# A change to a kernel

A Trainium2 kernel in raw Bass. Each change is traced through the code before it is run; then its result is given, and at the end why.

## The inputs

From the reference program:

~~~python
D_MODEL = 1024
BATCH = 1
SEQ = 256
DEPTH = 1
DEC_BATCH = 8
DEC_SEQ = 8
PAST_LEN = 2048
PAGE_SIZE = 128
MIX_WIDTH = D_MODEL
LRU_WIDTH = MIX_WIDTH // 2
SGU_WIDTH = MIX_WIDTH - LRU_WIDTH
HEAD_DIM = 64
LRU_HEADS = LRU_WIDTH // HEAD_DIM
SGU_HEADS = SGU_WIDTH // HEAD_DIM
N_OUT_GROUPS = MIX_WIDTH // HEAD_DIM
CHUNK = 128
CONV_WIDTH = 4
LRU_C = 8.0
IN_COLS = 2 * LRU_WIDTH + 2 * SGU_WIDTH
N_EXPERTS = 64
TOP_K = 8
EXPERT_DIM = D_MODEL // 4
SHARED_DIM = D_MODEL // 4
ROUTED_SCALE = 2.5
EPS = 1e-6
kernel_name = 'hymba_style_rglru_sgu_moe_adaln_step'
~~~

The reference program's inputs, by name, type and shape:

~~~text
x_prompt: float32 [1, 256, 1024]
x_sample: float32 [8, 8, 1024]
c_prompt: float32 [1, 1024]
c_sample: float32 [8, 1024]
state_lru_h: float32 [1, 8, 512]
state_conv: float32 [1, 8, 3, 512]
ada_w: float32 [1, 1024, 6144]
ada_b: float32 [1, 6144]
norm_mix_g: float32 [1, 1024]
norm_ffn_g: float32 [1, 1024]
w_in: float32 [1, 1024, 2048]
conv_w: float32 [1, 4, 512]
conv_b: float32 [1, 512]
gate_r_w: float32 [1, 8, 64, 64]
gate_r_b: float32 [1, 512]
gate_i_w: float32 [1, 8, 64, 64]
gate_i_b: float32 [1, 512]
lru_lambda: float32 [1, 512]
sgu_norm_g: float32 [1, 512]
sgu_w: float32 [1, 8, 128, 128]
sgu_b: float32 [1, 8, 128]
out_norm_g: float32 [1, 1024]
w_out: float32 [1, 1024, 1024]
router_w: float32 [1, 1024, 64]
router_bias: float32 [1, 64]
exp_w_gate: float32 [1, 64, 1024, 256]
exp_w_up: float32 [1, 64, 1024, 256]
exp_w_down: float32 [1, 64, 256, 1024]
shared_w_gate: float32 [1, 1024, 256]
shared_w_up: float32 [1, 1024, 256]
shared_w_down: float32 [1, 256, 1024]
final_norm_g: float32 [1024]
~~~

## The kernel

This version passes the check below. Parts that the changes do not touch are left out, as marked.

~~~python
from contextlib import ExitStack
import concourse.bass as bass
from concourse import mybir
F32 = mybir.dt.float32
U32 = mybir.dt.uint32
BF16 = mybir.dt.bfloat16
I32 = mybir.dt.int32
ALU = mybir.AluOpType
ACT = mybir.ActivationFunctionType
AX = mybir.AxisListType.X
P = 128
D = 1024
KT = D // P
NPR = 256
NB, NT = 8, 8
T = NPR + NB * NT
TILES = [(0, 128), (128, 128), (256, 64)]
# ... lines 18 to 20 left out
NE = 64
FE = 256
NSEQ = 9
EPS = 1e-6
HALF = D // 2
OOB = 2 * D
SLOTS = 4
U = 8
# ... lines 29 to 34 stand in the diff
SS = NT + CW - 1
def build(nc, io):
    with ExitStack() as ctx:
# ... lines 38 to 46 left out
        gu = [sb(f"gu{s}", [P, KT, 512]) for s in range(SLOTS)]
        guf = [g[:, :, :].rearrange("p k n -> p (k n)") for g in gu]
        dn = sb("dn", [P, SLOTS, 2 * D])
        x = sb("x", [P, 3, D])
        xn = sb("xn", [P, 3, D])
        xT = sb("xT", [P, KT, T])
        mb = sb("mb", [P, 2, 2, D])
        gmod = sb("gmod", [P, 2, D])
        gn = sb("gn", [P, D])
        sh = sb("sh", [P, 3, D])
        et = sb("et", [P, 7296])
        ident = sb("ident", [P, P])
# ... lines 59 to 66 left out
        iota_s = sb("iota_s", [P, 256])
# ... lines 68 to 70 left out
        ranks = iota_s[:, 224:232]
        sel = iota_s[0:8, 160:224]
        gnT, bsT = gbT[:, 0:8], gbT[:, 8:16]
        tokc = sb("tokc", [P, 3])
# ... lines 75 to 98 left out
        shf = sh[:, :, :].rearrange("p t n -> p (t n)")
# ... lines 100 to 105 left out
        xnf = xn[:, :, :].rearrange("p t n -> p (t n)")
# ... lines 107 to 115 left out
        up = part(512)
        hid_f = part(512)
# ... lines 118 to 124 stand in the diff
        wo_hi = hid_f[0:64, :]
        sqy = et[:, 3072:4096]
        assert o[0] <= 7296
        mbf = mb[:, :, :, :].rearrange("p a b n -> p (a b n)")
        score = mbf[:, 0:192].rearrange("p (t e) -> p t e", t=3)
        biased = mbf[:, 192:384].rearrange("p (t e) -> p t e", t=3)
        rest = mbf[:, 384:576].rearrange("p (t e) -> p t e", t=3)
        mask = mbf[:, 576:768].rearrange("p (t e) -> p t e", t=3)
        pos = mbf[:, 768:960].rearrange("p (t e) -> p t e", t=3)
        top = mbf[:, 960:984].rearrange("p (t e) -> p t e", t=3)
        cmax = mbf[:, 984:985]
        rsc = mbf[:, 988:991]
# ... lines 137 to 148 stand in the diff
            ld_router acc_zeroed zero_ready csilu tp_ready tp_evac mod_ready mod_evac sumsq sumsq_v rs_in rstd_ready
            modT_ready mix_coef mix_s mix_v mix_a gm_wrote gm_in fm_scaled fm_wrote fm_in gf_wrote gf_in up_moved wo_moved xn_done
# ... lines 151 to 160 stand in the diff
        ld_dn = [sem(f"ld_dn{i}") for i in range(SLOTS)]
        ld_shared_gu, ld_shared_dn = sem("ld_shared_gu"), sem("ld_shared_dn")
        gathered = [sem(f"gathered{i}") for i in range(XB)]
        gathered2 = [sem(f"gathered2_{i}") for i in range(XB)]
        scattered = [sem("scattered0"), sem("scattered1")]
# ... lines 166 to 178 left out
        SH_NO = NP
        E_NO = NP + 1
        SH_SLOT = SH_NO % SLOTS
# ... lines 182 to 190 left out
                return s["prj_ready"], prj_no[[("xa", CT - 1), ("ga", CT - 1), ("u", 2), ("v", 2)][j]] + 1
            return s["wout_ready"], 5
# ... lines 193 to 199 stand in the diff
                  + [f"z{t}{h}" for t in range(3) for h in range(2)] + ["pos"]):
            TP[n] = len(TP)
# ... lines 202 to 216 left out
        lam = chT[:, :, 39]
        sp = [small[:, 16 + 4 * n:20 + 4 * n] for n in range(8)]
# ... lines 219 to 228 stand in the diff
            sync.dma_start(crow[0:1, :], io["c_prompt"]).then_inc(s["ld_c"], 16)
            sync.dma_start(crow[1:NSEQ, :], io["c_sample"]).then_inc(s["ld_c"], 16)
            sync.dma_start(x[:, 0:2, :], io["x_prompt"][0].rearrange("(t p) n -> p t n", p=P)).then_inc(s["ld_x"], 16)
            sync.dma_start(x[0:64, 2, :], io["x_sample"].rearrange("b t n -> (b t) n")).then_inc(s["ld_x"], 16)
            for n, (kind, j) in enumerate(PIECES):
                if n == 6:
                    sync.dma_start(wnat, io["sgu_w"][0].rearrange("g p q -> p g q")).then_inc(s["ld_sgu"], 16)
                if n == 9:
                    sync.dma_start(vg_row, io["sgu_norm_g"].to_broadcast([P, W])).then_inc(s["ld_rows"], 16)
                    sync.dma_start(og_row, io["out_norm_g"][:, W:2 * W].to_broadcast([P, W])).then_inc(s["ld_rows"], 16)
                if n == 14:
                    sync.wait_ge(s["zero_ready"], 1)
                    for b in range(2):
                        sync.dma_start(acc_rows[b].rearrange("(p a) n -> p a n", p=P),
                                       gn[:, 0:HALF].rearrange("p (o n) -> p o n", o=1).to_broadcast([P, 5, HALF])).then_inc(s["acc_zeroed"], 16)
                if n == 12:
                    sync.dma_start(wrt[:, :, :], io["router_w"][0].rearrange("(p k) e -> p k e", k=KT)).then_inc(s["ld_router"], 16)
                    sync.dma_start(rbias[:, :], io["router_bias"].to_broadcast([P, NE])).then_inc(s["ld_router"], 16)
                if n >= SLOTS:
                    sync.wait_ge(*used(n - SLOTS))
                if kind == "mix":
                    sync.dma_start(guf[n % SLOTS].rearrange("p (k n) -> p k n", k=2), mix_p[:, 2 * j:2 * j + 2, 0:2 * D]).then_inc(ld_piece[n % SLOTS], 16)
                elif (kind, j) == ("in", 0):
                    sync.dma_start(gu[n % SLOTS][:, 0:4, :], win_p[0][:, 0:4, :]).then_inc(ld_piece[n % SLOTS], 16)
                    sync.dma_start(gu[n % SLOTS][:, 4:KT, :], win_p[0][:, 4:KT, :]).then_inc(s["ld_in0"], 16)
# ... lines 254 to 261 stand in the diff
                               io[name][0].rearrange("(p k) f -> p k f", k=KT)).then_inc(ld_shared_gu, 16)
            def load_gu(r, i, u):
                g = r * NE + i * U + u
                if isinstance(g, int) and g < SLOTS:
                    sync.wait_ge(*used(E_NO + g - SLOTS))
                else:
                    sync.wait_ge(s["gu_done"], g - (SLOTS - 1))
                e = i * U + u
                sync.dma_start(guf[gslot(u)][:, 0:KT * FE], eg[e]).then_inc(ld_gu[gslot(u)], 16)
# ... lines 271 to 279 stand in the diff
                return (i, u - 1) if u else (i - 1, U - 1)
            for u in range(3):
# ... lines 282 to 302 stand in the diff
                with sync.If(most > r * ROUND):
                    for u in range(U):
                        load_gu(r, 0, u)
                        if u:
                            load_dn(r, 0, u - 1)
                    with sync.Fori(1, NE // U) as i:
                        for u in range(U):
                            load_gu(r, i, u)
                            load_dn(r, *back(i, u))
                    load_dn(r, NE // U - 1, U - 1)
                    if r + 1 < ROUNDS:
# ... lines 314 to 320 stand in the diff
            for turn, t in enumerate(FIN_ORDER):
                t0, n = TILES[t]
                sync.wait_ge(s["out_done"], turn + 1)
                dst = io["y_prompt"][0, t0:t0 + n, :] if t < 2 else io["y_sample"].rearrange("b t n -> (b t) n")
                sync.dma_start(dst, xn[0:n, t, :]).then_inc(s["fin_step"], 16)
            sync.wait_ge(s["fin_step"], 48)
            sync.wait_ge(s["out_small"], 64)
            sync.wait_ge(s["v_out"], 16)
        @block.gpsimd
        def _(pool):
# ... lines 331 to 377 left out
            pool.dma_start(io["h_prompt"].rearrange("o b n -> (o b) n"), hrow[0:1, :]).then_inc(s["out_small"], 16)
            pool.dma_start(io["h_sample"].rearrange("o b n -> (o b) n"), hrow[1:9, :]).then_inc(s["out_small"], 16)
            pool.dma_start(io["conv_prompt"].rearrange("o b j n -> (o b j) n"), hrow[9:12, :]).then_inc(s["out_small"], 16)
            pool.dma_start(io["conv_sample"].rearrange("o b j n -> (o b j) n"), hrow[12:36, :]).then_inc(s["out_small"], 16)
            pool.wait_ge(s["mix_free"], 1)
            pool.memset(et[:, 0:2048], 0.0).then_inc(s["xg_zero"], 1)
            for t, (t0, n) in enumerate(TILES):
                pool.wait_ge(s["xn_ready"], t + 1)
                pool.dma_start(xn_rows[t0:t0 + n, :], xn[0:n, t, :]).then_inc(s["tok_written"], 16)
            pool.wait_ge(s["gf_wrote"], 64)
# ... lines 388 to 400 stand in the diff
                e = r * NE + i * U + u
                full = is_full(r, i, u)
                pool.wait_ge(s["idx_ready"], e + 1)
                if not (isinstance(e, int) and e < XB):
# ... lines 405 to 415 left out
            def scatter(r, i, u):
# ... lines 417 to 422 left out
                pool.indirect_dma_start(acc_rows[u % 2], bass.IndirectOffsetOnAxis(ap=idx[:, u, 0:1], axis=0),
                                        yo[:, u % 2, 0, :], None, bounds_check=2 * T - 1, oob_is_err=False,
                                        compute_op=ALU.add).then_inc(scattered[u % 2], 16)
                pool.wait_ge(s["y1_evac"], e + 1)
                pool.sem_inc(s["pool_go"], 1)
                with pool.If(full):
                    pool.indirect_dma_start(acc_rows[u % 2], bass.IndirectOffsetOnAxis(ap=idx[:, u, 1:2], axis=0),
                                            yo[:, u % 2, 1, :], None, bounds_check=2 * T - 1, oob_is_err=False,
                                            compute_op=ALU.add).then_inc(scattered[u % 2], 16)
                with pool.Else():
                    pool.dma_start(skipped[:, U + u:U + u + 1], halfc[0:1, :]).then_inc(scattered[u % 2], 16)
            def body(r, i, first=False, last=False):
# ... lines 435 to 451 stand in the diff
                body(r, NE // U - 1, last=True)
                scatter(r, NE // U - 1, U - 1)
            def scatters_landed(r):
                for b in range(2):
                    pool.wait_ge(scattered[b], 16 * NE * (r + 1))
# ... lines 457 to 468 left out
        def _(act):
            nl = [0]
            def link(ins):
                nl[0] += 1
                ins.then_inc(act_link, 1)
                act.wait_ge(act_link, nl[0])
# ... lines 475 to 499 left out
            def xT_back(name, t):
                t0, n = TILES[t]
# ... lines 502 to 579 left out
            for t, (t0, n) in enumerate(TILES):
                act.activation(score[0:n, t, :], bank[7][0:n, t * NE:(t + 1) * NE], ACT.Sigmoid).then_inc(s["sc_done"], 1)
            def shared_act(t):
                n = TILES[t][1]
                act.wait_ge(s["sh_ready"], t + 1)
                if t == 2:
                    act.wait_ge(s["tok_written"], 48)
                    act.activation(up_s, bank[4 + t][64:P, 0:FE], ACT.Copy).then_inc(s["up_moved"], 1)
                if t:
                    act.wait_ge(s["sh_hid"], t)
# ... lines 590 to 601 stand in the diff
            def gates(r, i, u):
                e = r * NE + i * U + u
                act.wait_ge(s["gu_done"], e + 1)
                if not (isinstance(e, int) and e == 0):
                    act.wait_ge(s["hid_ready"], e)
                act.activation(sg[0:64, :], bank[u % 2][0:64, :], ACT.Silu).then_inc(s["sg_evac"], 1)
                act.activation(up[0:64, :], bank[u % 2][64:P, :], ACT.Copy).then_inc(s["up_evac"], 1)
            def y1(r, i, u):
                e = r * NE + i * U + u
                act.wait_ge(s["y_ready"], e + 1)
                if not (isinstance(e, int) and e < 2):
# ... lines 613 to 656 stand in the diff
                    body(r, i)
                body(r, NE // U - 1, last=True)
# ... lines 659 to 674 left out
        def _(pe):
# ... lines 676 to 715 left out
            def tile_product(b, t, w, width, ks=range(KT)):
                t0, n = TILES[t]
                for k in ks:
                    if t < 2:
                        mm = pe.matmul(b[:, 0:width], xT[:, k, t0:t0 + n], w[:, k, :], start=(k == 0), stop=(k == KT - 1))
                    else:
                        for c in range(2):
                            mm = pe.matmul(b[64 * c:64 * c + 64, 0:width // 2], xT[:, k, t0:t0 + n],
                                           w[:, k, c * width // 2:(c + 1) * width // 2], start=(k == 0), stop=(k == KT - 1))
                return mm
# ... lines 726 to 741 left out
            def turn(name, done, t):
                t0, n = TILES[t]
# ... lines 744 to 819 left out
            def wout(t, ks):
                t0, n = TILES[t]
# ... lines 822 to 852 left out
            for c in range(CT):
                mm = pe.transpose(b[0:36, c * P:(c + 1) * P], hc[:, c, :], ident[:, :])
            mm.then_inc(s["tp_ready"], 1)
# ... lines 856 to 863 stand in the diff
                    mm = pe.matmul(bank[7][0:n, t * NE:(t + 1) * NE], xT[:, k, t0:t0 + n], wrt[:, k, :], start=(k == 0), stop=(k == KT - 1))
                mm.then_inc(s["logit_done"], 1)
# ... lines 866 to 871 left out
            tile_product(bank[4], 0, gu[SH_SLOT], 2 * FE, range(4, KT)).then_inc(s["sh_ready"], 1)
# ... lines 873 to 880 left out
            b = tp_wait("pos")
            for t, (t0, n) in enumerate(TILES):
                for q in range(t + 1):
                    m = TILES[q][1]
                    mm = pe.matmul(b[0:n, t * NE:(t + 1) * NE], (upper if q == t else ones)[0:m, 0:n], mask[0:m, q, :],
                                   start=(q == 0), stop=(q == t))
            for q in range(3):
                m = TILES[q][1]
# ... lines 889 to 909 stand in the diff
                pe.wait_ge(gathered2[u % XB], 4 * (e - u % XB) + 16)
                if isinstance(e, int) and e == 0:
                    pe.wait_ge(s["sc_done"], 3)
# ... lines 913 to 940 left out
                blocks(0).then_inc(s["gu_done"], 1)
            def turn_h(r, i, u, full):
# ... lines 943 to 949 stand in the diff
                    for j in range(2):
                        mm = pe.transpose(bank[4][:, (2 * b + j) * 64:(2 * b + j + 1) * 64], hid[0:64, b, j, :], ident[0:64, 0:64])
# ... lines 952 to 955 left out
            def down(r, i, u, full):
                e = r * NE + i * U + u
# ... lines 958 to 964 stand in the diff
                def blocks(b):
                    for j in range(2):
                        for c in range(2):
                            mm = pe.matmul(bank[5 + b][64 * c:64 * c + 64, :], hT[:, b, j, :],
                                           dn[:, dslot(u), j * D + c * HALF:j * D + (c + 1) * HALF], start=(j == 0), stop=(j == 1))
# ... lines 970 to 975 left out
            def body(r, i, first=False, last=False):
                now = is_full(r, i, 0)
# ... lines 978 to 1031 stand in the diff
                    body(r, i)
                before = body(r, NE // U - 1, last=True)
# ... lines 1034 to 1044 left out
        def _(dve):
            nl = [0]
            def link(ins):
                nl[0] += 1
                ins.then_inc(dve_link, 1)
                dve.wait_ge(dve_link, nl[0])
# ... lines 1051 to 1149 left out
            for k in range(CW):
                for c in range(CT):
                    for dst, src in ((xc[:, c, 0:NPR], xap[:, c, k:k + NPR]), (xcs[:, c], xas[:, c, :, k:k + NT])):
# ... lines 1153 to 1155 left out
                        else:
                            ins = dve.scalar_tensor_tensor(dst, src, wk, dst, ALU.mult, ALU.add)
# ... lines 1158 to 1168 left out
            dve.tensor_tensor(dd, aa, aa, ALU.mult).then_inc(s["lru_asq"], 1)
# ... lines 1170 to 1307 left out
            dve.tensor_tensor(gpart, score, over_e(rsc[:, 0:3]), ALU.mult).then_inc(s["route_step"], 1)
            link(dve.tensor_tensor_scan(rank.rearrange("p t e -> p (t e)"), restart.rearrange("p t e -> p (t e)"),
                                        mask.rearrange("p t e -> p (t e)"), 0.0, ALU.mult, ALU.add))
            dve.tensor_tensor(rank, rank, mask, ALU.mult).then_inc(s["route_step"], 1)
            b = tp_get("pos")
            for t, (t0, n) in enumerate(TILES):
                dve.tensor_copy(pos[0:n, t, :], b[0:n, t * NE:(t + 1) * NE]).then_inc(s["route_step"], 1)
            dve.wait_ge(s["route_step"], 13)
            def counts():
                link(dve.tensor_reduce(cmax, b[:, 3 * NE:4 * NE], AX, ALU.max))
                link(dve.tensor_copy(cnt_i[:, NE:NE + 1], cmax))
                dve.tensor_copy(cnt_i[:, 0:NE], b[:, 3 * NE:4 * NE]).then_inc(s["tp_evac"], 1)
                dve.wait_ge(s["tp_evac"], TP["pos"] + 1)
                dve.memset(spare, 0.0).then_inc(s["flags"], 1)
# ... lines 1322 to 1327 stand in the diff
                                  (bank[4 + t][0:n, FE:2 * FE] if t < 2 else up_s).rearrange("t (p j) -> t p j", j=2), ALU.mult).then_inc(s["sh_hid"], 1)
            def shared_turned(t):
                n = TILES[t][1]
# ... lines 1331 to 1357 stand in the diff
            def xt0(r, i, u):
                dve.wait_ge(s["xt_ready"], r * NE + i * U + u + 1)
                dve.tensor_copy(xt[:, 0].rearrange("p k h n -> p (k h n)"), bank[2][:, :]).then_inc(s["xt0_evac"], 1)
# ... lines 1361 to 1371 left out
                dve.tensor_copy(hT.rearrange("p b j n -> p (b j n)"), bank[4][:, 0:256]).then_inc(s["ht_evac"], 1)
            def y0(r, i, u):
                e = r * NE + i * U + u
# ... lines 1375 to 1421 stand in the diff
                ht(r, NE // U - 1, U - 1)
                y0(r, NE // U - 1, U - 1)
            def out(t):
                n = TILES[t][1]
                turn = FIN_ORDER.index(t)
                dve.wait_ge(s["fin_rs"], 2 * turn + 1)
                dve.tensor_scalar(frs[0:n, t:t + 1], fss[0:n, t:t + 1], 1.0 / D, EPS, ALU.mult, ALU.add).then_inc(s["rs_in"], 1)
                dve.wait_ge(s["rs_in"], 4 + 2 * turn + 1)
                dve.reciprocal(frs[0:n, t:t + 1], frs[0:n, t:t + 1]).then_inc(s["rs_in"], 1)
                dve.wait_ge(s["fin_rs"], 2 * turn + 2)
                dve.scalar_tensor_tensor(xn[0:n, t, :], xn[0:n, t, :], frs[0:n, t:t + 1], gn[0:n, :], ALU.mult, ALU.mult).then_inc(s["out_done"], 1)
# ... lines 1433 to 1447 left out
                dve.tensor_tensor(w, w, sh[0:n, t, :], ALU.add).then_inc(s["fin_sq"], 1)
                dve.wait_ge(s["fin_sq"], 3 * t + 1)
                dve.tensor_tensor(w, w, gmod[0:n, t // 2, :], ALU.mult).then_inc(s["fin_sq"], 1)
                dve.wait_ge(s["fin_sq"], 3 * t + 2)
                dve.tensor_tensor(w, w, x[0:n, t, :], ALU.add).then_inc(s["fin_sq"], 1)
# ... lines 1453 to 1461 left out
def kernel(**inputs):
# ... lines 1463 to 1466 left out
    arrays, io = {}, {}
    for name in _INS:
        a = np.ascontiguousarray(inputs[name])
        arrays[f"in_{name}"] = a
        io[name] = nc.dram_tensor(f"in_{name}", a.shape, mybir.dt.from_np(a.dtype), kind="ExternalInput").ap()
    for name, shape in _OUTS:
        io[name] = nc.dram_tensor(f"out_{name}", shape, F32, kind="ExternalOutput").ap()
# ... lines 1474 to 1476 left out
~~~

## The check

Each version is built for the chip and then run in the instruction-level simulator with its race detector on. The run must end, and the outputs must be finite and agree with the reference within bounds. A version can fail by a data race, a semaphore race, a deadlock, NaN or inf, wrong values, a read of memory that it has not written, or a refusal by the build. The simulator fills memory that was never written with NaN and refuses most reads of bytes that still belong to an earlier tile.

## Change 1, to the kernel above

~~~diff
--- before.py
+++ after.py
@@ -29,6 +29,7 @@
 XB = 4
 TOP = 8
 AHEAD = 3
+FIRST = 4
 ROUND = 128
 ROUNDS = -(-T // ROUND)
 SEG = NPR + CW - 1
@@ -118,7 +119,7 @@
         hid = hid_f.rearrange("p (s j f) -> p s j f", s=2, j=2)
         hT = part(256).rearrange("p (s j n) -> p s j n", s=2, j=2)
         yo = part(2048).rearrange("p (a s n) -> p a s n", a=2, s=2)
-        shid = et[:, o[0] - 768:o[0]].rearrange("p (t f) -> p t f", t=3)
+        shid = gn[:, 0:3 * FE].rearrange("p (t f) -> p t f", t=3)
         shT = et[:, o[0]:o[0] + 256].rearrange("p (j n) -> p j n", j=2)
         sgs = et[:, 5120:5376]
         up_s = xnf[0:64, 2 * D:2 * D + FE]
@@ -137,12 +138,16 @@
         rank = mbf[:, 1024:1216].rearrange("p (t e) -> p t e", t=3)
         restart = mbf[:, 1216:1408].rearrange("p (t e) -> p t e", t=3)
         gpart = mbf[:, 1408:1600].rearrange("p (t e) -> p t e", t=3)
-        KH = TOP // 2
+        BATCHES = ((0, 3), (3, 6), (6, 8))
+        xTf = xT[:, :, :].rearrange("p k t -> p (k t)")
         mk = mbf[:, 1600:3136].rearrange("p (k t e) -> p k t e", k=TOP, t=3)
         posk = mbf[:, 3136:3160].rearrange("p (k t) -> p k t", k=TOP)
-        prod = xnf[:, 2 * D + FE:3 * D].rearrange("p (k t e) -> p k t e", k=KH, t=3)
-        mv = et[:, 2048:5120].rearrange("p (k t e c) -> p k t e c", k=TOP, t=3, c=2)
+        mvd = mbf[:, 3160:3160 + 6 * FIRST].rearrange("p (t e c) -> p t e c", t=3, c=2)
+        prod = xnf[:, 2 * D + FE:2 * D + FE + 576].rearrange("p (k t e) -> p k t e", k=3, t=3)
+        mv = xTf[:, 0:2304].rearrange("p (b k t e c) -> p b k t e c", b=2, k=3, t=3, c=2)
         oh = shf.rearrange("p (k t n) -> p k t n", k=TOP, t=3)
+        ohd = oh[:, TOP - FIRST:TOP]
+        shw = shf[:, 0:2 * D]
         tt = mbf[:, 3840:4096].rearrange("p (e b c) -> p e b c", b=2, c=2)
         bank = [ctx.enter_context(nc.psum_tensor(f"bank{b}", [P, 512], F32)) for b in range(8)]
         names = """v_out consts consts_v cT_zero blk_zero ld_c ld_x ld_ch ld_adam ld_adab ld_gb ld_in0 sel_in ld_gnf gnf_zero mix_used ld_rg ld_sgu ld_wsn ld_rows
@@ -151,10 +156,10 @@
             xn_ready xn_free prj_ready prj_evac conv_step conv_done softp softp_exp expd lru_den lru_sqrt lru_h
             ya_sq gms_eps gms_sqrt ya_done msk gv_sq v_rs v_sqrt v_done yb_step yb_sqrt out_small wout_ready x2_done
             x2_sq rs2_in rs2 sc_done route_step routed logit_done mask_done tok_written sh_ready sh_act sh_hid
-            sh_down_ready sh_evac xg_zero adab_zero  lru_asq iota_in table_in h_ready
+            sh_down_ready xg_zero adab_zero  lru_asq iota_in h_ready
             h_evac gelu_half idx_ready xt_ready xt0_evac xt1_evac
             gu_done sg_evac up_evac hid_ready ht_ready ht_evac y_ready y0_evac y1_evac pool_go pad_set pos_shifted
-            flags fin_step mk_done mv_tok mv_gate oh_done tb_mm tt_done pre_done fin_sq fin_rs out_done gn_fin hc_done mix_free""".split()
+            flags fin_step mk_done mv_tok mv_gate oh_done tb_mm tt_done ohd_done dl_mm pre_done fin_sq fin_rs out_done gn_fin hc_done mix_free""".split()
         s = {n: sem(n) for n in names}
         ld_piece = [sem(f"ld_piece{i}") for i in range(SLOTS)]
         ld_gu = [sem(f"ld_gu{i}") for i in range(SLOTS)]
@@ -193,7 +198,7 @@
         def gslot(u):
             return (E_NO + u) % SLOTS
         def dslot(u):
-            return (1 + u) % SLOTS
+            return u % SLOTS
         TP = {}
         for n in (["c", "gb", "bs"] + [f"x{t}{h}" for t in range(3) for h in range(2)] + ["ch", "w0", "w1", "ws"]
                   + [f"g{c}" for c in range(CT)] + ["s0", "s1", "s2", "y0", "y1", "y2", "hc"]
@@ -219,10 +224,10 @@
         fss = small[:, 52:55]
         frs = small[:, 55:58]
         skipped = small[0:1, 24:24 + 2 * U]
-        def over_k(ap):
-            return ap.rearrange("p (o t) e -> p o t e", o=1).to_broadcast([P, KH, 3, NE])
-        def over_e(ap):
-            return ap.rearrange("p (t o) -> p t o", o=1).to_broadcast([P, 3, NE])
+        def over_k(ap, n):
+            return ap.rearrange("p (o t) e -> p o t e", o=1).to_broadcast([P, n, 3, NE])
+        def over_e(ap, n=NE):
+            return ap.rearrange("p (t o) -> p t o", o=1).to_broadcast([P, 3, n])
         block = ctx.enter_context(nc.Block())
         @block.sync
         def _(sync):
@@ -254,8 +259,6 @@
                 else:
                     src = {"ada": ada_p, "in": win_p, "out": wout_p}[kind][j]
                     sync.dma_start(gu[n % SLOTS][:, :, :], src).then_inc(ld_piece[n % SLOTS], 16)
-            sync.wait_ge(s["acc_zeroed"], 32)
-            sync.dma_start(gn[:, :], io["final_norm_g"].rearrange("(o n) -> o n", o=1).to_broadcast([P, D])).then_inc(s["gn_fin"], 16)
             sync.wait_ge(*used(SH_NO - SLOTS))
             for c, name in enumerate(("shared_w_gate", "shared_w_up")):
                 sync.dma_start(gu[SH_SLOT][:, :, c * FE:(c + 1) * FE],
@@ -271,9 +274,7 @@
                 sync.dma_start(guf[gslot(u)][:, KT * FE:2 * KT * FE], eu[e]).then_inc(ld_gu[gslot(u)], 16)
             def load_dn(r, i, u):
                 g = r * NE + i * U + u
-                if isinstance(g, int) and g == SLOTS - 1:
-                    sync.wait_ge(s["sh_down_ready"], 5)
-                elif not (isinstance(g, int) and g < SLOTS):
+                if not (isinstance(g, int) and g < SLOTS):
                     sync.wait_ge(s["y_ready"], g - (SLOTS - 1))
                 sync.dma_start(dn[:, dslot(u), :], ed[i * U + u]).then_inc(ld_dn[dslot(u)], 16)
             def back(i, u):
@@ -282,21 +283,23 @@
                 load_gu(0, 0, u)
             sync.wait_ge(s["ya_done"], CT)
             sync.wait_ge(s["mix_free"], 1)
-            sync.dma_start(dn[:, 0, :], io["shared_w_down"][0].rearrange("(p j) n -> p (j n)", j=2)).then_inc(ld_shared_dn, 16)
-            for u in range(2):
+            for u in range(3):
                 load_dn(0, 0, u)
             load_gu(0, 0, 3)
-            load_dn(0, 0, 2)
+            load_dn(0, 0, 3)
             load_gu(0, 0, 4)
+            sync.wait_ge(s["tb_mm"], TOP)
+            sync.dma_start(shw, io["shared_w_down"][0].rearrange("(p j) n -> p (j n)", j=2)).then_inc(ld_shared_dn, 16)
             for u in range(5, U):
                 load_gu(0, 0, u)
-                load_dn(0, 0, u - 2)
-            load_dn(0, 0, U - 2)
+                load_dn(0, 0, u - 1)
             with sync.Fori(1, NE // U) as i:
                 for u in range(U):
                     load_gu(0, i, u)
                     load_dn(0, *back(i, u))
             load_dn(0, NE // U - 1, U - 1)
+            sync.wait_ge(s["h_ready"], 3)
+            sync.dma_start(gn[:, :], io["final_norm_g"].rearrange("(o n) -> o n", o=1).to_broadcast([P, D])).then_inc(s["gn_fin"], 16)
             sync.wait_ge(s["flags"], 1)
             most = sync.value_load(cnt_i[0:1, NE:NE + 1], min_val=0, max_val=T)
             def more_rounds(r):
@@ -314,7 +317,7 @@
                         more_rounds(r + 1)
             more_rounds(1)
             sync.wait_ge(s["routed"], 1)
-            sync.wait_ge(s["pre_done"], 3)
+            sync.wait_ge(s["pre_done"], 6)
             for t, (t0, n) in enumerate(TILES):
                 for b, dst in ((0, xn), (1, sh)):
                     sync.dma_start(dst[0:n, t, :], acc_rows[b][2 * t0:2 * (t0 + n), :].rearrange("(p h) n -> p (h n)", h=2)).then_inc(acc_back[t], 16)
@@ -388,13 +391,14 @@
             get_mods(5, gmod[:, 0, :], gmod[0:64, 1, :], "gf_in")
             pool.iota(iota_s[:, 0:P].rearrange("p (a g b) -> p a g b", a=4, g=8), allow_small_or_imprecise_dtypes=True,
                       pattern=[[32, 4], [1, 8], [8, 4]], base=0, channel_multiplier=0).then_inc(s["iota_in"], 1)
-            def moving(r):
-                if r:
-                    for b in range(2):
-                        pool.wait_ge(scattered[b], 16 * NE * r)
-                for h in range(2):
-                    pool.wait_ge(s["mk_done"], 2 * r + h + 1)
-                    pool.tensor_tensor(mv[:, KH * h:KH * h + KH, :, :, 1], mk[:, KH * h:KH * h + KH], over_k(gpart), ALU.mult).then_inc(s["mv_gate"], 1)
+            def moving(r, h):
+                a, b = BATCHES[h]
+                pool.wait_ge(s["mk_done"], 3 * r + h + 1)
+                if h == 0 and r == 0:
+                    pool.wait_ge(s["sh_ready"], 3)
+                if h == 2:
+                    pool.wait_ge(s["tb_mm"], TOP * r + 3)
+                pool.tensor_tensor(mv[:, h % 2, 0:b - a, :, :, 1], mk[:, a:b], over_k(gpart, b - a), ALU.mult).then_inc(s["mv_gate"], 1)
             def is_full(r, i, u):
                 return pool.value_load(cnt_i[0:1, bass.ds(i * U + u, 1)], min_val=0, max_val=T) > (r * ROUND + 64)
             def gather(r, i, u):
@@ -435,17 +439,24 @@
                 for u in range(U):
                     if not (last and u >= U - AHEAD):
                         gather(r, i + (u + AHEAD) // U, (u + AHEAD) % U)
+                    if first and r == 0 and u == 0:
+                        moving(0, 2)
                     if not (first and u == 0):
                         scatter(r, i if u else i - 1, (u - 1) % U)
             def rounds(r):
-                moving(r)
-                if r == 0:
+                if r:
+                    for h in range(3):
+                        moving(r, h)
+                else:
                     pool.wait_ge(s["flags"], 1)
                     pool.wait_ge(s["tok_written"], 48)
                     pool.wait_ge(s["xg_zero"], 1)
                     pool.wait_ge(s["acc_zeroed"], 32)
                 for u in range(AHEAD):
                     gather(r, 0, u)
+                if r == 0:
+                    moving(0, 0)
+                    moving(0, 1)
                 body(r, 0, first=True)
                 with pool.Fori(1, NE // U - 1) as i:
                     body(r, i)
@@ -590,12 +601,6 @@
                 act.activation(sgs[0:n, :], bank[4 + t][0:n, 0:FE], ACT.Silu).then_inc(s["sh_act"], 1)
             act.wait_ge(s["gf_wrote"], 64)
             shared_act(0)
-            def shared_out(t):
-                n = TILES[t][1]
-                for c in range(2):
-                    act.wait_ge(s["sh_down_ready"], min(2 * t + c, 4) + 1)
-                    b = bank[5 + c][:, :] if t < 2 else bank[5][64 * c:64 * c + 64, :]
-                    act.activation(sh[0:n, t, c * HALF:(c + 1) * HALF], b, ACT.Copy).then_inc(s["sh_evac"], 1)
             def xt1(r, i, u):
                 act.wait_ge(s["xt_ready"], r * NE + i * U + u + 1)
                 act.activation(xt[:, 1].rearrange("p k h n -> p (k h n)"), bank[3][:, :], ACT.Copy).then_inc(s["xt1_evac"], 1)
@@ -613,44 +618,55 @@
                     act.wait_ge(scattered[u % 2], 16 * (e - u % 2))
                 else:
                     act.wait_ge(s["sh_hid"], 3)
-                    act.wait_ge(s["h_ready"], 3)
                 act.activation(yo[:, u % 2, 1, :], bank[6][:, :], ACT.Copy, scale=tt[:, bass.ds(i * U + u, 1), 1, 1]).then_inc(s["y1_evac"], 1)
             def body(r, i, first=False, last=False):
                 for u in range(U):
                     gates(r, i, u)
                     if first and r == 0 and u == 0:
-                        shared_out(1)
-                        shared_out(2)
+                        moving_tokens(0, 2)
                     if not (last and u == U - 1):
                         xt1(r, i + (u + 1) // U, (u + 1) % U)
+                    if first and r == 0 and u == 0:
+                        spread_table(0)
                     if not (first and u == 0):
                         y1(r, i if u else i - 1, (u - 1) % U)
             def moving_tokens(r, h):
-                if r and h == 0:
-                    for b in range(2):
-                        act.wait_ge(scattered[b], 16 * NE * r)
-                act.wait_ge(s["mk_done"], 2 * r + h + 1)
+                a, b = BATCHES[h]
+                act.wait_ge(s["mk_done"], 3 * r + h + 1)
+                if h == 0 and r == 0:
+                    act.wait_ge(s["sh_ready"], 3)
+                if h == 2:
+                    act.wait_ge(s["tb_mm"], TOP * r + 3)
                 for t in range(3):
-                    act.activation(mv[:, KH * h:KH * h + KH, t, :, 0], mk[:, KH * h:KH * h + KH, t, :], ACT.Copy, scale=tokc[:, t:t + 1]).then_inc(s["mv_tok"], 1)
+                    act.activation(mv[:, h % 2, 0:b - a, t, :, 0], mk[:, a:b, t, :], ACT.Copy, scale=tokc[:, t:t + 1]).then_inc(s["mv_tok"], 1)
+            def spread_first():
+                act.wait_ge(s["dl_mm"], FIRST)
+                for b in range(2):
+                    for h in range(2):
+                        act.activation(tt[64 * h:64 * h + 64, 0:FIRST, b, :],
+                                       bank[7][64 * b:64 * b + 64, 256:256 + 2 * FIRST].rearrange("p (e c) -> p e c", c=2),
+                                       ACT.Copy).then_inc(s["tt_done"], 1)
             def spread_table(r):
                 act.wait_ge(s["tb_mm"], TOP * (r + 1))
+                e0 = FIRST if r == 0 else 0
                 if r:
                     act.wait_ge(s["y0_evac"], NE * r)
                 for b in range(2):
                     for h in range(2):
-                        act.activation(tt[64 * h:64 * h + 64, :, b, :], bank[7][64 * b:64 * b + 64, 0:2 * NE].rearrange("p (e c) -> p e c", c=2),
+                        act.activation(tt[64 * h:64 * h + 64, e0:NE, b, :], bank[7][64 * b:64 * b + 64, 2 * e0:2 * NE].rearrange("p (e c) -> p e c", c=2),
                                        ACT.Copy).then_inc(s["tt_done"], 1)
-                act.wait_ge(s["tt_done"], 4 * (r + 1))
+                act.wait_ge(s["tt_done"], 4 * (r + 2))
             def rounds(r):
-                moving_tokens(r, 0)
-                if r == 0:
+                if r:
+                    for h in range(3):
+                        moving_tokens(r, h)
+                    spread_table(r)
+                else:
+                    spread_first()
                     shared_act(1)
-                moving_tokens(r, 1)
-                if r == 0:
+                    moving_tokens(0, 0)
+                    moving_tokens(0, 1)
                     shared_act(2)
-                spread_table(r)
-                if r == 0:
-                    shared_out(0)
                 xt1(r, 0, 0)
                 body(r, 0, first=True)
                 with act.Fori(1, NE // U - 1) as i:
@@ -856,8 +872,6 @@
             wout(1, range(4, KT))
             turn("z", "xn_ready", 0)
             wout(2, range(4, KT))
-            def shared_gu(t):
-                tile_product(bank[4 + t], t, gu[SH_SLOT], 2 * FE).then_inc(s["sh_ready"], 1)
             def logits(t):
                 t0, n = TILES[t]
                 for k in range(KT):
@@ -889,21 +903,28 @@
                 mm = pe.matmul(b[:, 3 * NE:4 * NE], ones[0:m, :], mask[0:m, q, :], start=(q == 0), stop=(q == 2))
             mm.then_inc(s["tp_ready"], 1)
             tile_product(bank[5], 1, gu[SH_SLOT], 2 * FE, range(5, KT)).then_inc(s["sh_ready"], 1)
-            def table(r):
-                for k in range(TOP):
-                    n = r * TOP + k
-                    if k % KH == 0:
-                        pe.wait_ge(s["mv_tok"], 6 * r + 3 * (k // KH + 1))
-                        pe.wait_ge(s["mv_gate"], 2 * r + k // KH + 1)
-                    pe.wait_ge(s["oh_done"], n + 1)
-                    if n == 0:
-                        pe.wait_ge(s["sc_done"], 3)
-                    elif k == 0:
-                        pe.wait_ge(s["tt_done"], 4 * r)
+            def table(r, h):
+                a, b = BATCHES[h]
+                pe.wait_ge(s["mv_tok"], 9 * r + 3 * (h + 1))
+                pe.wait_ge(s["mv_gate"], 3 * r + h + 1)
+                for k in range(a, b):
+                    pe.wait_ge(s["oh_done"], r * TOP + k + 1)
+                    if k == 0:
+                        pe.wait_ge(s["tt_done"], 4 * (r + 1))
+                        if r:
+                            pe.wait_ge(s["pre_done"], 6)
                     for t, (t0, m) in enumerate(TILES):
-                        mm = pe.matmul(bank[7][:, 0:2 * NE], oh[0:m, k, t, :], mv[0:m, k, t].rearrange("p e c -> p (e c)"),
+                        mm = pe.matmul(bank[7][:, 0:2 * NE], oh[0:m, k, t, :], mv[0:m, h % 2, k - a, t].rearrange("p e c -> p (e c)"),
                                        start=(k == 0 and t == 0), stop=(k == TOP - 1 and t == 2))
                     mm.then_inc(s["tb_mm"], 1)
+            def lists():
+                pe.wait_ge(s["route_step"], 15)
+                pe.wait_ge(s["sc_done"], 3)
+                for e in range(FIRST):
+                    pe.wait_ge(s["ohd_done"], e + 1)
+                    for t, (t0, m) in enumerate(TILES):
+                        mm = pe.matmul(bank[7][:, 256 + 2 * e:258 + 2 * e], ohd[0:m, e, t, :], mvd[0:m, t, e, :], start=(t == 0), stop=(t == 2))
+                    mm.then_inc(s["dl_mm"], 1)
             def turn_x(r, i, u, full):
                 e = r * NE + i * U + u
                 pe.wait_ge(gathered[u % XB], 4 * (e - u % XB) + 16)
@@ -943,7 +964,7 @@
                 e = r * NE + i * U + u
                 pe.wait_ge(s["hid_ready"], e + 1)
                 if isinstance(e, int) and e == 0:
-                    pe.wait_ge(s["h_evac"], 3)
+                    pe.wait_ge(s["sh_hid"], 3)
                 else:
                     pe.wait_ge(s["ht_evac"], e)
                 def half(b):
@@ -958,7 +979,7 @@
                 pe.wait_ge(ld_dn[dslot(u)], 4 * (e - u % SLOTS) + 16)
                 pe.wait_ge(s["ht_evac"], e + 1)
                 if isinstance(e, int) and e == 0:
-                    pe.wait_ge(s["sh_evac"], 6)
+                    pe.wait_ge(s["sh_hid"], 3)
                 else:
                     pe.wait_ge(s["y0_evac"], e)
                     pe.wait_ge(s["y1_evac"], e)
@@ -978,54 +999,56 @@
                 before = None if first else is_full(r, i - 1, U - 1)
                 for u in range(U):
                     gate_up(r, i, u, now)
+                    now_shared = first and r == 0 and u >= U - 6
                     if first and r == 0 and u == 0:
-                        shared_down(1)
-                        shared_down(2)
+                        table(0, 0)
+                        table(0, 1)
                     if before is not None:
                         turn_h(r, i if u else i - 1, (u - 1) % U, before)
+                    if now_shared and u % 2 == 0:
+                        shared_turn((u - U + 6) // 2)
                     after = None
                     if not (last and u == U - 1):
                         after = is_full(r, i + (u + 1) // U, (u + 1) % U)
                         turn_x(r, i + (u + 1) // U, (u + 1) % U, after)
+                    if first and r == 0 and u == 0:
+                        table(0, 2)
                     if before is not None:
                         down(r, i if u else i - 1, (u - 1) % U, before)
+                    if now_shared:
+                        shared_down(u - U + 6)
                     before, now = now, after
                 return before
-            def shared_down(t):
-                t0, n = TILES[t]
+            def shared_turn(t):
+                n = TILES[t][1]
                 pe.wait_ge(s["sh_hid"], t + 1)
                 if t:
-                    pe.wait_ge(s["h_evac"], t)
+                    pe.wait_ge(s["pre_done"], 2 * t)
+                else:
+                    pe.wait_ge(s["tt_done"], 8)
                 for j in range(2):
-                    mm = pe.transpose(bank[4][:, j * P:j * P + n], shid[0:n, t, j * P:(j + 1) * P], ident[0:n, 0:n])
+                    mm = pe.transpose(bank[7][:, j * P:j * P + n], shid[0:n, t, j * P:(j + 1) * P], ident[0:n, 0:n])
                 mm.then_inc(s["h_ready"], 1)
-                if t == 0:
+            def shared_down(m):
+                t, c = m // 2, m % 2
+                n = TILES[t][1]
+                if m:
+                    pe.wait_ge(s["pre_done"], m)
+                else:
                     pe.wait_ge(ld_shared_dn, 16)
-                    pe.wait_ge(s["sh_hid"], 2)
-                    pe.wait_ge(s["sh_act"], 3)
-                else:
-                    pe.wait_ge(s["sh_evac"], 2 * t)
                 pe.wait_ge(s["h_evac"], t + 1)
-                def product(c, j):
-                    dst = bank[5 + c][:, :] if t < 2 else bank[5][64 * c:64 * c + 64, :]
-                    return pe.matmul(dst, shT[:, j, 0:n], dn[:, 0, j * D + c * HALF:j * D + (c + 1) * HALF],
-                                     start=(j == 0), stop=(j == 1))
-                if t < 2:
-                    for c in range(2):
-                        product(c, 0)
-                        product(c, 1).then_inc(s["sh_down_ready"], 1)
-                else:
-                    for j in range(2):
-                        product(0, j)
-                        mm = product(1, j)
-                    mm.then_inc(s["sh_down_ready"], 1)
+                for j in range(2):
+                    mm = pe.matmul(bank[7][0:n, :], shT[:, j, 0:n], shw[:, j * D + c * HALF:j * D + (c + 1) * HALF], start=(j == 0), stop=(j == 1))
+                mm.then_inc(s["sh_down_ready"], 1)
             def rounds(r):
                 if r == 0:
-                    shared_gu(2)
-                table(r)
-                if r == 0:
-                    shared_down(0)
+                    tile_product(bank[6], 2, gu[SH_SLOT], 2 * FE, range(4))
+                    lists()
+                    tile_product(bank[6], 2, gu[SH_SLOT], 2 * FE, range(4, KT)).then_inc(s["sh_ready"], 1)
                     pe.wait_ge(s["flags"], 1)
+                else:
+                    for h in range(3):
+                        table(r, h)
                 turn_x(r, 0, 0, is_full(r, 0, 0))
                 body(r, 0, first=True)
                 with pe.Fori(1, NE // U - 1) as i:
@@ -1322,6 +1345,7 @@
             def shared_hidden(t):
                 n = TILES[t][1]
                 dve.wait_ge(s["sh_act"], t + 1)
+                dve.wait_ge(s["acc_zeroed"], 32)
                 if t == 2:
                     dve.wait_ge(s["up_moved"], 1)
                 dve.tensor_tensor(shid[0:n, t, :].rearrange("t (j p) -> t p j", j=2), sgs[0:n, :].rearrange("t (p j) -> t p j", j=2),
@@ -1331,27 +1355,47 @@
                 dve.wait_ge(s["h_ready"], t + 1)
                 if t:
                     dve.wait_ge(s["sh_down_ready"], 2 * t)
-                dve.tensor_copy(shT[:, :, 0:n], bank[4][:, 0:2 * P].rearrange("p (j n) -> p j n", j=2)[:, :, 0:n]).then_inc(s["h_evac"], 1)
+                dve.tensor_copy(shT[:, :, 0:n], bank[7][:, 0:256].rearrange("p (j n) -> p j n", j=2)[:, :, 0:n]).then_inc(s["h_evac"], 1)
+            def shared_sum(m):
+                t, c = m // 2, m % 2
+                n = TILES[t][1]
+                y, cols = bank[7][0:n, :], slice(c * HALF, (c + 1) * HALF)
+                if m == 0:
+                    dve.wait_ge(s["gf_in"], 32)
+                dve.wait_ge(s["sh_down_ready"], m + 1)
+                link(dve.tensor_tensor(y, y, gmod[0:n, t // 2, cols], ALU.mult))
+                dve.tensor_tensor(x[0:n, t, cols], x[0:n, t, cols], y, ALU.add).then_inc(s["pre_done"], 1)
+            def first_lists():
+                dve.wait_ge(s["out_small"], 64)
+                dve.tensor_tensor(mvd[:, :, :, 0], mask[:, :, 0:FIRST], over_e(tokc[:, :], FIRST), ALU.mult).then_inc(s["route_step"], 1)
+                dve.tensor_copy(mvd[:, :, :, 1], gpart[:, :, 0:FIRST]).then_inc(s["route_step"], 1)
+                for e in range(FIRST):
+                    dve.tensor_tensor(ohd[:, e], iota_s[:, 0:P].rearrange("p (o n) -> p o n", o=1).to_broadcast([P, 3, P]),
+                                      pos[:, :, e:e + 1].to_broadcast([P, 3, P]), ALU.is_equal).then_inc(s["ohd_done"], 1)
             def one_hots(r, h):
-                ks = slice(KH * h, KH * h + KH)
+                a, b = BATCHES[h]
+                n = b - a
                 if h == 0:
                     if r:
                         dve.wait_ge(s["tb_mm"], TOP * r)
                     else:
-                        dve.wait_ge(s["out_small"], 64)
                         dve.wait_ge(s["tok_written"], 48)
-                dve.tensor_tensor(mk[:, ks], over_k(rank), ranks[:, ks].rearrange("p (k o q) -> p k o q", o=1, q=1).to_broadcast([P, KH, 3, NE]),
+                if h == 1 and r == 0:
+                    dve.wait_ge(s["dl_mm"], FIRST)
+                dve.tensor_tensor(mk[:, a:b], over_k(rank, n), ranks[:, a:b].rearrange("p (k o q) -> p k o q", o=1, q=1).to_broadcast([P, n, 3, NE]),
                                   ALU.is_equal).then_inc(s["mk_done"], 1)
-                dve.wait_ge(s["mk_done"], 2 * r + h + 1)
-                link(dve.tensor_tensor(prod, mk[:, ks], over_k(pos), ALU.mult))
-                link(dve.tensor_reduce(posk[:, ks, :], prod, AX, ALU.add))
-                for k in range(KH * h, KH * h + KH):
+                dve.wait_ge(s["mk_done"], 3 * r + h + 1)
+                link(dve.tensor_tensor(prod[:, 0:n], mk[:, a:b], over_k(pos, n), ALU.mult))
+                link(dve.tensor_reduce(posk[:, a:b, :], prod[:, 0:n], AX, ALU.add))
+                for k in range(a, b):
                     dve.tensor_tensor(oh[:, k], iota_s[:, 0:P].rearrange("p (o n) -> p o n", o=1).to_broadcast([P, 3, P]),
                                       posk[:, k, :].rearrange("p (t o) -> p t o", o=1).to_broadcast([P, 3, P]), ALU.is_equal).then_inc(s["oh_done"], 1)
             def index(r, i, u):
                 e = r * NE + i * U + u
-                if isinstance(i, int) and i == 0 and u == 0:
-                    dve.wait_ge(s["tt_done"], 4 * (r + 1))
+                if r == 0 and isinstance(e, int) and e == 0:
+                    dve.wait_ge(s["tt_done"], 4)
+                if isinstance(i, int) and i == 0 and u == (0 if r else FIRST):
+                    dve.wait_ge(s["tt_done"], 4 * (r + 2))
                 if not (isinstance(e, int) and e < U):
                     dve.wait_ge(scattered[u % 2], 16 * (e - u % 2) - 16 * (U - 2))
                 dve.tensor_scalar(idx[:, u, :], tt[:, bass.ds(i * U + u, 1), :, 0].rearrange("p e b -> p (e b)"), halfc[:, 0:1], None, ALU.add).then_inc(s["idx_ready"], 1)
@@ -1375,47 +1419,49 @@
                 dve.wait_ge(s["y_ready"], e + 1)
                 if not (isinstance(e, int) and e < 2):
                     dve.wait_ge(scattered[u % 2], 16 * (e - u % 2))
-                else:
-                    dve.wait_ge(s["h_ready"], 3)
                 dve.tensor_scalar(yo[:, u % 2, 0, :], bank[5][:, :], tt[:, bass.ds(i * U + u, 1), 0, 1], None, ALU.mult).then_inc(s["y0_evac"], 1)
             def body(r, i, first=False, last=False):
                 for u in range(U):
                     before = (r, i if u else i - 1, (u - 1) % U)
                     if not (first and u == 0):
                         ht(*before)
-                    if not (last and u >= U - AHEAD - 1):
+                    now_shared = first and r == 0 and u >= U - 6
+                    if now_shared and u % 2 == 0:
+                        shared_turned((u - U + 6) // 2)
+                    late = first and r == 0 and u == 0
+                    if not (late or last and u >= U - AHEAD - 1):
                         index(r, i + (u + AHEAD + 1) // U, (u + AHEAD + 1) % U)
-                    if first and r == 0 and u == 0:
-                        shared_turned(1)
-                        shared_turned(2)
                     if not (last and u == U - 1):
                         xt0(r, i + (u + 1) // U, (u + 1) % U)
                     hidden(r, i, u)
+                    if late:
+                        index(r, 0, FIRST)
                     if not (first and u == 0):
                         y0(*before)
+                    if now_shared:
+                        shared_sum(u - U + 6)
             def rounds(r):
                 if r == 0:
                     dve.wait_ge(s["iota_in"], 1)
-                one_hots(r, 0)
                 if r == 0:
+                    first_lists()
                     counts()
+                    for u in range(AHEAD + 1):
+                        index(0, 0, u)
                     shared_hidden(0)
-                one_hots(r, 1)
-                if r == 0:
+                    one_hots(0, 0)
                     shared_hidden(1)
+                    one_hots(0, 1)
+                    xt0(0, 0, 0)
                     shared_hidden(2)
-                for u in range(AHEAD + 1):
-                    index(r, 0, u)
-                if r == 0:
-                    shared_turned(0)
-                xt0(r, 0, 0)
+                    one_hots(0, 2)
+                else:
+                    for h in range(3):
+                        one_hots(r, h)
+                    for u in range(AHEAD + 1):
+                        index(r, 0, u)
+                    xt0(r, 0, 0)
                 body(r, 0, first=True)
-                if r == 0:
-                    dve.wait_ge(s["gf_in"], 32)
-                    dve.wait_ge(s["sh_evac"], 6)
-                    for t, (t0, n) in enumerate(TILES):
-                        link(dve.tensor_tensor(sh[0:n, t, :], sh[0:n, t, :], gmod[0:n, t // 2, :], ALU.mult))
-                        dve.tensor_tensor(x[0:n, t, :], x[0:n, t, :], sh[0:n, t, :], ALU.add).then_inc(s["pre_done"], 1)
                 with dve.Fori(1, NE // U - 1) as i:
                     body(r, i)
                 body(r, NE // U - 1, last=True)
~~~

### Trace

1. Hunks in order.
- `FIRST = 4` is new. `shid` moves from the tail of `et` to `gn[:, 0:768]`.
- `BATCHES` gives (0,3), (3,6), (6,8). `mv` moves to `xTf[:, 0:2304]`, with two buffers. `mvd` takes `mbf` 3160:3184, `prod` takes 576 columns, `ohd` is `oh[:, 4:8]`, `shw` is `shf[:, 0:2048]`.
- Semaphore names: `sh_evac` and `table_in` go; `ohd_done` and `dl_mm` come.
- `dslot(u)` becomes `u % 4`; `over_k` and `over_e` take a count.
- Sync: the `gn` load moves behind `h_ready` 3, `shared_w_down` goes to `shw` behind `tb_mm` 8, and the `dn` order changes. `pre_done` becomes 6.
- Pool: `moving(r, h)` per batch.
- Act: `shared_out` is gone, `spread_first` is new, `spread_table` starts at `e0`.
- PE: `lists`, `table(r, h)`; the shared down product moves to bank 7 inside the first body.
- DVE: `first_lists`, `shared_sum`, new batch order.

2. Sizes. `xT` has 8*320 = 2560 columns and `mv` needs 2*3*3*64*2 = 2304. `mvd` needs 3*4*2 = 24 and ends at 3184, below `tt` at 3840; `posk` ends at 3160. `prod` needs 3*3*64 = 576, starting after `up_s`. `oh` is 8*3*128 = 3072, all of `sh`; `ohd` is columns 1536:3072. All fit.

3. `shid` in `gn`: the zero rows there are read by the `acc_rows` DMAs. `dve.wait_ge(s["acc_zeroed"], 32)` stands before each write. The final norm row overwrites `gn` after `sync.wait_ge(s["h_ready"], 3)`, and `h_ready` 3 comes from the last transpose of `shid`. Matmuls complete in program order, as the Trainium skill's TensorE page has it, so the earlier reads are done too.

4. `ohd` against `oh`. Batch 0 writes k = 0..2, columns 0:1152, disjoint from 1536 on. Batch 1 writes k = 3..5 after `dve.wait_ge(s["dl_mm"], FIRST)`, when `lists` has read all four. `first_lists` waits for `out_small` 64 before touching `sh`, the same wait the old `one_hots` had there; `tok_written` 48 still precedes `prod`.

5. `mv` in `xT`. PE reads `xT` for logits and the shared gate product. Both writers wait for `sh_ready` 3 at h = 0, and 3 is the end of tile 2's second half, the last printed reader. Batch 2 reuses buffer 0 behind `tb_mm` 8r+3, that is, k = 0..2 done. In round 1, batch 0 needs `mk_done` 4, which DVE gives only after `tb_mm` 8. PE asks for `mv_tok` 9r+3(h+1) and `mv_gate` 3r+h+1; three token writes and one gate write per batch give those numbers.

6. Bank 7. `lists` writes 256:264 after `sc_done` 3, as closed groups one after another, so a later start clears nothing still open. `table` k = 0 waits `tt_done` 4, the four copies of `spread_first`. `shared_turn(0)` waits `tt_done` 8. `shared_down(2t)` waits `h_evac` t+1 before overwriting the transposes. `shared_down(m)` waits `pre_done` m, and `shared_turn(t)` waits `pre_done` 2t. Round 1's table waits `pre_done` 6. No two engines meet there unordered. The open half of bank 6 during `lists` is another bank.

7. `shared_sum`: the product writes PSUM in fp32 with one PSUM input and `gmod` from SBUF; then `x` plus PSUM. Both have one PSUM tensor input, so the form is legal. `link` orders the pair. `shT` reuse waits `sh_down_ready` 2t.

8. `tt`. Indices 0..3 follow `tt_done` 4; index 4 is moved behind `hidden(0)` and waits 8; `spread_table(0)` writes only entries 4..63, disjoint from what `y0` and `index` read for 0..3. Round 1: 4+4+4 = 12 = 4*(1+2), agreeing on Act and DVE.

9. Does the first body deadlock?
- PE: `lists`, `turn_x(0)`, `gate_up(0)`, `table(0,0)`, `table(0,1)`, `turn_x(1)`, `table(0,2)`.
- DVE: `first_lists`, `counts`, indices 0..3, hidden 0, batch 0, hidden 1, batch 1, `xt0(0)`, hidden 2, batch 2.
- Act: `spread_first`, shared 1, tokens 0 and 1, shared 2, `xt1(0)`, gates 0, tokens 2, `xt1(1)`, `spread_table`.
- Pool: gathers 0..2, gates 0 and 1, gather 3, gate 2.
- `xt0(0)` needs gather 0, which needs index 0: earlier on DVE. `shared_act(2)` needs `sh_hid` 2: earlier. `table(0,2)` needs batch 2, which needs `shared_act(2)`: earlier on Act. `xt1(1)` needs `turn_x(1)`, which precedes `table(0,2)`. Index 4 needs `spread_table`, after `table(0,2)`. No cycle.

10. Sync. `load_gu(4)` waits `gu_done` 1, met before the tables. Then `tb_mm` 8 falls in trip u = 0, before anything needs gate 5. `load_dn(4)` waits `y_ready` 1, from `down(0)` at u = 1. `down(4)` wants `ld_dn[0]` at 4*4+16 = 32, the second load of slot 0. Middle trip e = 12: 64, the fourth load. Fine. `shw` overwrites `oh` after all table matmuls; round 1 rewrites `oh` after DVE has itself waited for `sh_down_ready` 6.

11. The interleave at u = 2..7: PE does `turn_h(u-1)`, `shared_turn`, `turn_x`, `down(u-1)`, `shared_down(u-2)`; DVE does `ht`, `shared_turned`, index, `xt0`, `hidden`, `y0`, `shared_sum(u-2)`. Same order on both sides, and the `pre_done` needed at u was given at u-1. Last trip u = 7: `shared_down(5)` waits 5, then 6 is reached.

12. Removed waits. `y0` drops `h_ready` 3: `shid` no longer lies under `yo`, and `y_ready` 1 follows `down(0)`, which waits `sh_hid` 3, so `sgs` has been read. `y1` keeps `sh_hid` 3. `turn_h` and `down` at e = 0 wait `sh_hid` 3 for banks 4 to 6: reads by Act and DVE are over then. Pool and Act drop `scattered` at r > 0 because `mv` left `et`.

13. Values in `first_lists`: tokens are masked by `mask`, the gate column is a plain copy of `gpart`. Could unchosen tokens with an equal `pos` add gates? That depends on whether `score` was masked before `gpart = score * rsc`; those lines are left out. `rsc` as a normaliser of chosen scores makes a masked `score` likely, but it is not shown. Also `tokc` is now read by DVE; its writer is left out. `lists` waits `route_step` 15 = 13 + 2, covering `mvd`.

14. Weighing: every order checked closes on a printed line. The riskiest new access is `ohd` and `shw` sharing `sh` with `oh`, closed by `dl_mm` FIRST and `tb_mm` TOP. The remaining doubt is the unmasked gate of step 13, which would give wrong values. The forecast is a pass.

Verdict before the run: it passes the check (chance of passing: 77 in 100).

### Result

The version passed the check. It also gave the right result on a Trainium2 chip.

## Why change 1 passed

A near version failed with a data race:

~~~text
PsumBankConflict: PSUM bank conflict (core 0): DVE READ(bank4) and the earlier PE WRITE(bank4) both use PSUM bank 4, partitions 0-31, and nothing orders them: the earlier instruction is PE instruction #795 and engine DVE is only synchronized with PE instructions through #793.
Prior Instruction I-6943 :  PE Matmult out=[dt.float32@bank4_set+384:[[512, 128], [1, 128]]] in=[dt.float32@ident_set:[[128, 128], [1, 128]], dt.float32@gn_set+128:[[1024, 128], [1, 128]]] start_tensor_calc=True stop_tensor_calc=True is_transpose=True tile_size=(128, 128) tile_position=(0, 0)  update:S[h_ready]++1
[cut]
~~~

From that version to this one:

~~~diff
--- before.py
+++ after.py
@@ -910,7 +910,8 @@
                 for k in range(a, b):
                     pe.wait_ge(s["oh_done"], r * TOP + k + 1)
-                    if k == 0 and r:
+                    if k == 0:
                         pe.wait_ge(s["tt_done"], 4 * (r + 1))
-                        pe.wait_ge(s["pre_done"], 6)
+                        if r:
+                            pe.wait_ge(s["pre_done"], 6)
                     for t, (t0, m) in enumerate(TILES):
                         mm = pe.matmul(bank[7][:, 0:2 * NE], oh[0:m, k, t, :], mv[0:m, h % 2, k - a, t].rearrange("p e c -> p (e c)"),
@@ -1023,7 +1024,9 @@
                 pe.wait_ge(s["sh_hid"], t + 1)
                 if t:
-                    pe.wait_ge(s["h_evac"], t)
+                    pe.wait_ge(s["pre_done"], 2 * t)
+                else:
+                    pe.wait_ge(s["tt_done"], 8)
                 for j in range(2):
-                    mm = pe.transpose(bank[4][:, 256 + j * P:256 + j * P + n], shid[0:n, t, j * P:(j + 1) * P], ident[0:n, 0:n])
+                    mm = pe.transpose(bank[7][:, j * P:j * P + n], shid[0:n, t, j * P:(j + 1) * P], ident[0:n, 0:n])
                 mm.then_inc(s["h_ready"], 1)
             def shared_down(m):
@@ -1034,5 +1037,4 @@
                 else:
                     pe.wait_ge(ld_shared_dn, 16)
-                    pe.wait_ge(s["tt_done"], 8)
                 pe.wait_ge(s["h_evac"], t + 1)
                 for j in range(2):
@@ -1354,5 +1356,5 @@
                 if t:
                     dve.wait_ge(s["sh_down_ready"], 2 * t)
-                dve.tensor_copy(shT[:, :, 0:n], bank[4][:, 256:512].rearrange("p (j n) -> p j n", j=2)[:, :, 0:n]).then_inc(s["h_evac"], 1)
+                dve.tensor_copy(shT[:, :, 0:n], bank[7][:, 0:256].rearrange("p (j n) -> p j n", j=2)[:, :, 0:n]).then_inc(s["h_evac"], 1)
             def shared_sum(m):
                 t, c = m // 2, m % 2
~~~

The easiest place to break is the PSUM bank that takes the transposes of `shid` in the first body. At u = 2 PE runs `turn_h`, whose transposes write `bank[4]`, and right after it `shared_turn(0)`. DVE's `ht` copies `bank[4][:, 0:256]` in that same stretch.

The near version put the `shid` transposes into `bank[4][:, 256 + j * P:...]`: other columns, same bank. Its message shows this: PE #795 writes `bank4_set+384` from `gn_set+128`, the j = 1 transpose for t = 0, while DVE reads bank 4 and is synchronized only through #793. The reader is likely `ht`; #793 would then be the end of `turn_h`, two transposes earlier. The PSUM page and the message give the rule: two engines on one bank and quadrant collide, whatever the columns.

Here the transposes go to `bank[7]`. Act's table reads end before `pe.wait_ge(s["tt_done"], 8)`. DVE's sums end before `pe.wait_ge(s["pre_done"], 2 * t)`. DVE's copy to `shT` ends before `shared_down`, which waits for `h_evac`. The added wait for `tt_done` 4 at k = 0 orders `spread_first`'s reads before `table`; whether its absence alone fails was not run.

The trace in hindsight. The forecast was right. Step 6 decided it: it takes bank 7 access by access, and its waits (`tt_done` 4 and 8, `h_evac` t+1, `pre_done` m and 2t) are the printed ones. Recounted: `mvd` ends at 3184, the lists at column 264, `ld_dn` asks 32 at e = 4 and 64 at e = 12, `tt_done` reaches 12 in round 1. Step 14 named the sharing of `sh` as the riskiest access, whereas the near run failed at the bank choice that step 6 covers. Step 13 rested on left-out lines, for the masking of `score` and the writer of `tokc`; the right values in the simulator and on the chip settle that doubt for the inputs run.

To carry over. When PE work is moved in between other PE work, list for its PSUM bank every reader and writer on other engines in that stretch, by bank and not by column, and find the wait that orders each one.
